# A change to a kernel

A Trainium2 kernel in raw Bass. Each change is traced through the code before it is run; then its result is given, and at the end why.

## The inputs

From the reference program:

~~~python
D_MODEL = 1024
BATCH = 1
SEQ = 256
DEPTH = 2
N_MIXERS = 3
BLOCK = 128
NORM_EPS = 1e-6
SB_HEADS = 16
SB_HEAD_DIM = 64
SB_WIDTH = SB_HEADS * SB_HEAD_DIM
MLA_HEADS = 8
MLA_NOPE_DIM = 128
MLA_ROPE_DIM = 64
MLA_QK_DIM = MLA_NOPE_DIM + MLA_ROPE_DIM
MLA_V_DIM = 128
MLA_Q_RANK = 256
MLA_KV_RANK = 128
MLA_WIDTH = MLA_HEADS * MLA_V_DIM
ROPE_THETA = 10000.0
SWA_HEADS = 16
SWA_KV_HEADS = 4
SWA_GROUP = SWA_HEADS // SWA_KV_HEADS
SWA_HEAD_DIM = 64
SWA_WINDOW = 128
SWA_WIDTH = SWA_HEADS * SWA_HEAD_DIM
DEPTH_2 = 1
GRID_W = 64
CTX_LEN = 256
N_MOD = 6
EPS = 1e-6
NEG_INF = -1e30
D_MIX = D_MODEL
NA_HEAD_DIM = 64
D_NA = D_MIX // 2
NA_HEADS = D_NA // NA_HEAD_DIM
NA_WIN_H = 8
NA_WIN_W = 16
RPB_H = 2 * NA_WIN_H - 1
RPB_W = 2 * NA_WIN_W - 1
D_HY = D_MIX // 4
HY_ORDER = 2
HY_SHORT = 3
HY_EMB = 33
HY_FILT = 64
HY_FAST_DECAY = 0.3
HY_SLOW_DECAY = 1.5
HY_TARGET = 1e-2
D_CF = D_MIX - D_NA - D_HY
CF_KERNEL = 31
D_IN = 3 * D_NA + (HY_ORDER + 1) * D_HY + 2 * D_CF
def setup_inputs(seed=0):
    out = dict(first_inputs(seed))
    for name, value in second_inputs(seed + 1).items():
        if name != "x":
            out[name + "_2"] = value
    return out
def setup_inputs(seed=0):
    import zlib
    import numpy as np
    out = dict(_drawn_inputs(seed))
    spreads = {}
    factors = {'l0_norm': 4.179,
     'l1_norm': 8.0,
     'l1_q_a_norm': 8.0,
     'l1_kv_a_norm': 8.0,
     'l1_q_head_norm': 8.0,
     'l1_k_head_norm': 8.0,
     'ctx_2': 2.844,
     'b_mod_2': 4.706,
     'norm1_g_2': 8.0,
     'norm2_g_2': 28.059,
     'na_rpb_2': 64.0,
     'hy_short_b_2': 21.529,
     'hy_filt_b1_2': 8.0,
     'hy_filt_freq_2': 8.0,
     'hy_filt_b2_2': 8.0,
     'cf_dw_b_2': 64.0,
     'cf_ln_g_2': 200.0,
     'cf_ln_b_2': 200.0,
     'final_norm_g_2': 25.26,
     'cf_dw_w_2': 3.109}
    for name, (base, spread) in spreads.items():
        noise = np.random.default_rng([zlib.crc32(name.encode()), seed]).standard_normal(out[name].shape)
        drawn = base * np.exp(spread * noise) if base else spread * noise
        out[name] = jnp.asarray(drawn.astype(out[name].dtype))
    for name, factor in factors.items():
        out[name] = (out[name] * factor).astype(out[name].dtype)
    return out
~~~

## The kernel

This version passes the check below. Parts that the changes do not touch are left out, as marked.

~~~python
import math
from contextlib import ExitStack
import numpy as np
import concourse.bass as bass
from concourse import mybir
F32 = mybir.dt.float32
F32R = mybir.dt.float32r
ALU = mybir.AluOpType
ACT = mybir.ActivationFunctionType
AX = mybir.AxisListType
T = 256
D = 1024
NEG = -1e30
NSLOT = 6
SLOT = 4096
TWO_PI = 2.0 * math.pi
MAGIC = 1.5 * 2.0 ** 23
COLS = {}
def _cols_layout():
    at = 0
    for name, n in [("l0_norm", 8), ("l1_norm", 8), ("q_a", 2), ("kv_a", 1), ("gq", 1), ("gk", 1),
                    ("b_mod", 48), ("norm1", 8), ("norm2", 8), ("final", 8), ("c", 16),
                    ("sw", 18), ("sb", 6), ("bd", 4), ("cw", 62), ("cb", 2), ("lng", 2), ("lnb", 2), ("four", 16)]:
        COLS[name] = (at, n)
        at += n
    return at
NCOL = _cols_layout()
CONST = {}
KEPT = {"n32": (0, 32), "ident": (32, 128), "iota": (160, 32)}
NKEPT = 192
def _const_layout():
    at = 0
    for name, n in [("nones", 128), ("ntri", 128),
                    ("cap", 128), ("caus", 128), ("cosd", 128), ("sind", 128),
                    ("fwd", 1024), ("nyq", 256), ("inv", 1024)]:
        CONST[name] = (at, n)
        at += n
    return at
NCONST = _const_layout()
def build_program(nc, ins, outs):
    with ExitStack() as ctx:
        _program(nc, ins, outs, ctx)
SEMS = """
ld_x0 ld_x1 ld_x2 ld_x3 ones ld_pc ld_cc ld_hf ld_row ld_ctx ld_crow ld_w0 ld_w1 ld_w2
w0_hi w0_lo w_hi w_lo proj
rms_sq rms_s1 rms_cp rms_s2 rms_rt rms_rc rms_o x_hi x_lo sp_hi sp_lo res
# ... lines 47 to 53 stand in the diff
ml_s ml_mx ml_e ml_r ml_p ml_t ml_tc ml_o ml_u
pad mix nqk nv hc_d cf_d cf_p cf_a cf_m
na_s na_mx na_e na_p na_t na_tc na_o na_u
hy_t hy_tc hy_f hy_m hy_mp hy_i hy_g
rt_p rt_d rt_w rt_a rt_tr rt_h rt_hc rt_top rt_sl rt_gm rt_x rt_xa rt_xd
me_pc me_h1 me_h2 me_h3 me_h4 me_gx me_gt me_sg me_y0 me_y1 me_sp me_sc
out
""".split()
NB = 4
NMOE = NSLOT + 6
def _pairs():
    out = [("l0_w_in", 0, 256), ("l0_w_in", 256, 256)]
    out += [("l0_w_in", a, 512) for a in (512, 1024, 1536, 3072, 3584, 2048, 2560)]
    out += [("l0_w_out", a, 512) for a in (0, 512)]
    out += [("l1_w_in", 0, 448), ("l1_w_in", 448, 512), ("l1_w_in", 960, 512)]
    out += [("l1_w_out", a, 512) for a in (0, 512)]
    out += [("w_in_2", 512, 512), ("w_in_2", 2048, 512), ("w_in_2", 2560, 256)]
    out += [("w_in_2", 1024, 512), ("w_in_2", 1536, 512), ("w_in_2", 0, 512)]
    out += [("w_out_2", a, 512) for a in (0, 512)]
    return out
PAIRS = _pairs()
FIRSTC = [0]
for _p in PAIRS:
    FIRSTC.append(FIRSTC[-1] + _p[2])
FIRST = [0]
for _p in PAIRS:
    FIRST.append(FIRST[-1] + (_p[2] + 255) // 256)
def _chunks():
    out = []
    for p, (_, _, n) in enumerate(PAIRS):
        for a in range(0, n, 256):
            out.append(dict(p=p, a=a, z=min(a + 256, n)))
    return out
CHUNKS = _chunks()
def _stream():
    out = []
    def pair(*ps):
        for p in ps:
            out.extend([("W", p), ("H", p)])
    def mod(*ms):
        out.extend(("M", m) for m in ms)
    pair(0, 1, 2, 3, 4)
    mod(4)
    pair(5, 6)
    mod(5)
    pair(7, 8)
    mod(6)
    pair(9, 10)
    mod(7)
    pair(11, 12)
    mod(8)
    out.append(("Q", 0))
    pair(13)
    mod(0, 1)
# ... lines 108 to 158 left out
def _program(nc, I, O, ctx):
# ... lines 160 to 190 left out
    BB = late1[:, 0:8 * T]
# ... lines 192 to 198 left out
    b16 = nc.alloc_sbuf_tensor_at("b16", [128, 512], mybir.dt.bfloat16, offset=few_at + 4 * (13 * T + 128))
    identb, causb = b16[:, 0:128], b16[:, 128:256]
    capb = b16[:, 256:512].rearrange("p (a t) -> p a t", a=2)
# ... lines 202 to 207 left out
    def c_(name, a=None, b=None):
        t, (at, n) = (KC, KEPT[name]) if name in KEPT else (CC, CONST[name])
        return t[:, at + (a or 0):at + (n if b is None else b)]
# ... lines 211 to 215 left out
    def r_(ap):
        return bass.AP(twins[ap.tensor.name], ap.offset, ap.ap)
    def two(b):
        return bank[b][:, :].rearrange("p (c t) -> p c t", c=2)
    mm = lambda e, o, l, r, st, sp_=True, sk=False: e.matmul(o, l, r, start=st, stop=sp_, skip_group_check=sk)
# ... lines 221 to 229 left out
    bc = lambda c: BB[:, c * T:(c + 1) * T]
# ... lines 231 to 253 left out
    def conv_hi(e, k):
# ... lines 255 to 259 left out
        e.activation(r_(h[:, :, c["a"]:c["z"]]), w[:, :, c["a"]:c["z"]], ACT.Copy).then_inc(s["w_hi"], 1)
    def conv_lo(e, k):
# ... lines 262 to 264 left out
        e.tensor_tensor(r_(w), w, r_(h), ALU.subtract).then_inc(s["w_lo"], 1)
    w0h = lambda u, i: view((u, 0))[:, 2 * i:2 * i + 2, :]
    def conv_hi0(e, i):
# ... lines 268 to 271 left out
        e.activation(r_(w0h("H", i)), w0h("W", i), ACT.Copy).then_inc(s["w0_hi"], 1)
    def conv_lo0(e, i):
        e.wait_ge(s["w0_hi"], i + 1)
        e.tensor_tensor(r_(w0h("W", i)), w0h("W", i), r_(w0h("H", i)), ALU.subtract).then_inc(s["w0_lo"], 1)
    def pe_idle(e, n, b=5):
        for _ in range(n):
            mm(e, bank[b][:, 256:384], c_("ident"), c_("ident"), True, True, True)
    def pe_idle0(e, n):
        e.wait_ge(s["pad"], 1)
        for _ in range(n):
            mm(e, bank[3][:, :], identb, b16[:, :], True, True, True)
# ... lines 283 to 287 left out
    def pe_proj(e, g, hi, lo, ready=None, cs=range(8), first=True, last=True, at=None):
# ... lines 289 to 295 left out
        for n in range(2):
            a = j * 256 + n * 128
            o = bank[pb(g) if at is None else at][:, n * T:(n + 1) * T]
            for c in cs:
# ... lines 300 to 304 left out
                h, l = r_(H[:, c, a:a + 128]), r_(W[:, c, a:a + 128])
                mm(e, o, h, r_(hi(c)), st, part, part)
                mm(e, o, h, r_(lo(c)), False, part, part)
                i = mm(e, o, l, r_(hi(c)), False, part or c == cs[-1], part)
        if last:
            i.then_inc(s["proj"], 1)
    def pe_tok(e, g, hi, lo, ready=None):
# ... lines 312 to 318 left out
        for c in range(8):
            if ready is not None:
                e.wait_ge(s[ready[0]], ready[1](c))
            mm(e, o, r_(hi(c)[:, ts]), r_(H[:, c, :]), c == 0, False)
            mm(e, o, r_(hi(c)[:, ts]), r_(W[:, c, :]), False, False)
            i = mm(e, o, r_(lo(c)[:, ts]), r_(H[:, c, :]), False, c == 7)
# ... lines 325 to 334 left out
    def pe_rms_sum(e, nu, scr):
        b = rms_bank(nu)
        if nu == 0:
            e.wait_ge(s["ones"], 2)
        elif nu >= 2:
            e.wait_ge(s["rms_rt"], ROOTS[nu - 1])
        for c in range(8):
            e.wait_ge(s["rms_sq"], 8 * nu + c + 1)
            i = mm(e, b[32 * (c % 4):32 * (c % 4) + 32, 0:T], c_("n32"), scr(c), c < 4, c >= 4, True)
        i.then_inc(s["rms_s1"], 1)
    def pe_rms_sum4(e, cs):
        if cs[0] == 0:
            e.wait_ge(s["rms_rt"], ROOTS[3])
        for c in cs:
            e.wait_ge(s["rms_sq"], 32 + c + 1)
            i = mm(e, bank[4][32 * (c % 4):32 * (c % 4) + 32, 0:T], c_("n32"), vc(c), c < 4, c >= 2, True)
        if cs[-1] == 5:
            i.then_inc(s["rms_s1"], 1)
    def pe_rms_col(e):
# ... lines 354 to 356 left out
        for t in range(2):
            mm(e, b[:, t:t + 1], nrow(4)[:, t * 128:(t + 1) * 128], c_("n32", 0, 1), t == 0, True, True)
# ... lines 359 to 363 left out
    def pe_rms_all(e, nu):
        b = rms_bank(nu)
        e.wait_ge(s["rms_cp"], nu + 1)
        if nu in (0, 2):
            for t in range(2):
                mm(e, b[:, t:t + 1], nrow(nu)[:, t * 128:(t + 1) * 128], c_("n32", 0, 1), True, True, True)
        mm(e, b[:, T:2 * T], c_("nones"), nrow(nu), True, True, True).then_inc(s["rms_s2"], 1)
# ... lines 371 to 402 left out
    def act_x_hi(e, c, g, hi):
        e.activation(r_(hi(c)), xc(c), ACT.Copy, scale=g(c)).then_inc(s["x_hi"], 1)
    def dve_x_lo(e, sg, c, g, hi, out):
        e.wait_ge(s["x_hi"], 8 * sg + c + 1)
        e.scalar_tensor_tensor(r_(out(c)), xc(c), g(c), r_(hi(c)), ALU.mult, ALU.subtract).then_inc(s["x_lo"], 1)
    def act_h_hi(e, sg, c, hi, out, bias):
        e.wait_ge(s["rms_o"], 8 * (sg - 2) + c + 1)
        e.activation(r_(hi(c)), out(c), ACT.Identity, bias=bias(c)).then_inc(s["x_hi"], 1)
    def dve_h_lo(e, sg, c, hi, out, bias):
        e.wait_ge(s["x_hi"], 8 * sg + c + 1)
        e.scalar_tensor_tensor(r_(out(c)), out(c), bias(c), r_(hi(c)), ALU.add, ALU.subtract).then_inc(s["x_lo"], 1)
    def x_ready(sg):
        return "x_lo", lambda c: 8 * sg + c + 1
    def act_split_u(e, n, c, hi):
        e.activation(r_(hi(c)), uc(c), ACT.Copy).then_inc(s["sp_hi"], 1)
    def dve_split_u(e, n, c, hi):
        e.wait_ge(s["sp_hi"], n + 1)
        e.tensor_tensor(r_(uc(c)), uc(c), r_(hi(c)), ALU.subtract).then_inc(s["sp_lo"], 1)
    sil = BB[:, 1792:2048]
# ... lines 422 to 424 left out
    mtmp = BB[:, 0:512]
# ... lines 426 to 446 left out
    def pe_mod_tr(e):
        e.wait_ge(s["mod_a"], 1)
        for j in range(4):
            k = e.transpose(bank[5][:, j * 128:(j + 1) * 128], mtmp[:, j * 128:(j + 1) * 128], c_("ident"))
        k.then_inc(s["mod_t"], 1)
    def act_mod(e):
        e.wait_ge(s["mod_p"], 4)
        e.activation(mtmp, bank[5][:, :], ACT.Copy).then_inc(s["mod_a"], 1)
# ... lines 455 to 494 left out
    hf_u, hf_k, hf_h = BB[0:64, 1024:1280], BB[0:64, 1280:1536], BB[0:64, 1536:1792]
# ... lines 496 to 527 left out
    def dve_filters(e, step):
        if step in (1, 3):
# ... lines 530 to 535 left out
            e.tensor_scalar(hf_k, hf_k, MAGIC, None, ALU.subtract).then_inc(s["hf_d"], 1)
# ... lines 537 to 543 left out
        elif step in (4, 5):
            t = step - 4
            o2 = lambda a: a.rearrange("p (o c) -> p o c", o=2)
            dcf = BB[:, t * 512:t * 512 + 256].unsqueeze(1).broadcast_to([128, 2, 256])
            dcb = BB[:, t * 512 + 256:t * 512 + 512].unsqueeze(1).broadcast_to([128, 2, 256])
# ... lines 549 to 554 left out
            e.tensor_tensor(diff[:, t, :], summ[:, t, :], hf_tmp, ALU.subtract).then_inc(s["hf_d"], 1)
            e.wait_ge(s["hf_d"], 17 + 4 * t)
            e.tensor_tensor(summ[:, t, :], summ[:, t, :], hf_tmp, ALU.add).then_inc(s["hf_d"], 1)
    def act_filters(e, step):
# ... lines 559 to 563 left out
        elif step >= 6:
            d = step - 6
            e.wait_ge(s["hf_p"], 7 + d)
            e.activation(HF[d][0], bank[6 + d % 2][:, :], ACT.Copy).then_inc(s["hf_a"], 1)
# ... lines 568 to 577 left out
        o = G[:, 512 * j:512 * j + 512]
        e.wait_ge(s["gate_t"], n + 1)
        e.scalar_tensor_tensor(o, tmp, 1.0, o, ALU.add, ALU.mult).then_inc(s["gate"], 1)
    gt0 = lambda j: U[:, 512 * j:512 * j + 512]
    gt1 = lambda j: BB[:, 512 + 512 * (j % 2):1024 + 512 * (j % 2)]
    def dve_residual(e, g, c, scale=None):
        e.wait_ge(s["proj"], g + 1)
        for n in range(2):
            o = bank[pb(g)][:, n * T:(n + 1) * T]
            if scale is None:
                e.tensor_tensor(xc(c + n), o, xc(c + n), ALU.add).then_inc(s["res"], 1)
            else:
                e.scalar_tensor_tensor(xc(c + n), o, scale(c + n), xc(c + n), ALU.mult, ALU.add).then_inc(s["res"], 1)
    sb_e1 = lambda h: R[:, (h % 4) * 384:(h % 4 + 1) * 384] if h >= 4 else (S, U)[h // 2][:, (h % 2 + 2) * 384:(h % 2 + 3) * 384]
    def sb_L(h):
        if h < 4:
            return (S, U)[h // 2][:, (h % 2) * 384:(h % 2 + 1) * 384]
        return hT[:, (h % 6) * 384:(h % 6 + 1) * 384] if h % 6 < 5 else R[:, 1536:1920]
    sb_w = lambda h: S[:, (h % 4) * 384:(h % 4 + 1) * 384]
    sb_b = lambda h: bank[(4, 5, 7, 0, 1, 2)[h % 6]]
    def pe_sb_z(e, i):
        hs = (2 * i, 2 * i + 1)
        e.wait_ge(s["l0_qk"], 5 + i // 2)
        if i >= 3:
            e.wait_ge(s["sb_a"], 2 * i - 4)
        elif i == 0:
            e.wait_ge(s["hf_a"], 7)
            e.wait_ge(s["rms_rt"], ROOTS[1])
            e.wait_ge(s["b16"], 4)
        else:
            e.wait_ge(s["l0_v"], 2 * i - 1)
        q = {h: A[64 * (h % 2):64 * (h % 2) + 64, (h // 2) * T:(h // 2 + 1) * T] for h in hs}
        k_ = {h: A[64 * (h % 2):64 * (h % 2) + 64, (8 + h // 2) * T:(9 + h // 2) * T] for h in hs}
        for h in hs:
            mm(e, sb_b(h)[:, 0:256], k_[h][:, 0:128], q[h], True, True, True)
        for h in hs:
            mm(e, sb_b(h)[:, 256:384], k_[h][:, 128:256], q[h][:, 128:256], False, True, True)
        for h in hs:
            k = mm(e, sb_b(h)[:, 0:384].rearrange("p (a t) -> p a t", a=3)[:, 0:3:2, :], identb, capb, False, True, True)
        k.then_inc(s["sb_z"], 1)
    def dve_sb_z(e, h):
        e.wait_ge(s["sb_z"], h // 2 + 1)
        if h >= 4:
            e.wait_ge(s["sb_L"], h - 3)
        elif h == 2:
            e.wait_ge(s["gate"], 4)
        e.tensor_scalar(sb_e1(h), sb_b(h)[:, 0:384], 30.0, None, ALU.min).then_inc(s["sb_mn"], 1)
    def dve_sb_L(e, h):
        e.wait_ge(s["sb_ln"], 2 * h + 2)
        if h >= 6:
            e.wait_ge(s["sb_c"], h - 5)
        e.tensor_tensor(sb_L(h), sb_e1(h), sb_b(h)[:, 0:384], ALU.max).then_inc(s["sb_L"], 1)
    def act_sb_z(e, h):
        e.wait_ge(s["sb_mn"], h + 1)
# ... lines 632 to 643 stand in the diff
            e.wait_ge(s["sb_o"], (h - 4) // 2 + 1)
        e.activation(sb_w(h), sb_b(h)[:, 0:384], ACT.Exp).then_inc(s["sb_a"], 1)
    def pe_sb_o(e, i):
        hs = (2 * i, 2 * i + 1)
        e.wait_ge(s["sb_a"], 2 * i + 2)
        if i:
            e.wait_ge(s["sb_u"], i)
        else:
            e.wait_ge(s["l0_v"], 4)
        for h in hs:
            mm(e, bank[6][64 * (h % 2):64 * (h % 2) + 64, 0:256], V[:, h * 64:h * 64 + 64], sb_w(h)[:, 0:256], True, True, True)
        for h in hs:
            k = mm(e, bank[6][64 * (h % 2):64 * (h % 2) + 64, 128:256], V[:, 1024 + h * 64:1088 + h * 64], sb_w(h)[:, 256:384], False, True, True)
        k.then_inc(s["sb_o"], 1)
    def dve_sb_o(e, i):
        e.wait_ge(s["sb_o"], i + 1)
        e.wait_ge(s["gate"], i // 2 + 1)
        e.scalar_tensor_tensor(uc(i), bank[6][:, 0:256], 0.5, gc(i), ALU.mult, ALU.mult).then_inc(s["sb_u"], 1)
    lat = [S[:, 0:448], S[:, 448:896]]
    lat_sq = [S[:, 1024:1472], S[:, 1536:1984]]
    latT = v3(R, 3)
    qnT, knT = v3(A, 8), v3(A, 8, T, at=8 * T)
    qrT, krT = v3(hT, 4), v3(hT, 4, T, at=4 * T)
    qt = [S[:, 0:1536], U[:, 0:1536]]
    qrp = [S[:, 1536:2048], U[:, 1536:2048]]
    ktk = [S[:, 0:1024], U[:, 0:1024]]
    krb = [R[:, 5 * T:5 * T + 512], R[:, 7 * T:7 * T + 512]]
    sqb = krb
    ssq, ssk, scq, rk = sm[:, 64:80], sm[:, 80:96], sm[:, 96:112], sm[:, 112:128]
    pe_rope = R[:, 3 * T:3 * T + 128]
    t1 = R[:, 4 * T:4 * T + 64]
    cosd = lambda t: c_("cosd", 64 * t, 64 * t + 64)
    sind = lambda t: c_("sind", 64 * t, 64 * t + 64)
    TURN = (4, 6, 7)
    def wait_turn(e, n):
        if n >= 3:
            e.wait_ge(s[TURN3[n - 3][0]], TURN3[n - 3][1])
    st4 = sm[:, 40:48].rearrange("p (t k) -> p t k", t=2)
    ssl = sm[:, 32:40].rearrange("p (t k) -> p t k", t=2)
    def act_lat_stats(e):
        for t in range(2):
            e.wait_ge(s["lat"], t + 1)
            for k, (a, z) in enumerate(((0, 256), (256, 384), (384, 448))):
                e.activation(lat_sq[t][:, a:z], lat[t][:, a:z], ACT.Square, accum_out=sm[:, 32 + 4 * t + k:33 + 4 * t + k]).then_inc(s["st_a"], 1)
        e.wait_ge(s["st_d"], 2)
        e.activation(st4[:, :, 0:2], st4[:, :, 0:2], ACT.Sqrt).then_inc(s["st_a"], 1)
        e.preload_act_table_set("exp_and_others")
    def dve_lat_stats(e):
        e.wait_ge(s["st_a"], 6)
        e.tensor_scalar(st4[:, :, 0:1], ssl[:, :, 0:1], 1.0 / 256, 1e-6, ALU.mult, ALU.add).then_inc(s["st_d"], 1)
        e.tensor_scalar(st4[:, :, 1:2], ssl[:, :, 1:2], 1.0 / 128, 1e-6, ALU.mult, ALU.add).then_inc(s["st_d"], 1)
        e.wait_ge(s["st_a"], 7)
        e.reciprocal(st4[:, :, 0:2], st4[:, :, 0:2]).then_inc(s["st_d"], 1)
        e.wait_ge(s["st_d"], 3)
        for t in range(2):
# ... lines 699 to 701 left out
    def pe_lat_tr(e):
        for t in range(2):
            e.wait_ge(s["st_d"], 2 * t + 5)
            for j in range(3):
                b, o = (6, j * T) if j < 2 else (7, 0)
                k = e.transpose(bank[b][:, o + t * 128:o + t * 128 + 128], lat[t][:, j * 128:(j + 1) * 128], c_("ident"))
        k.then_inc(s["lt_p"], 1)
    def act_lat_tr(e):
        e.wait_ge(s["lt_p"], 1)
        for j in range(3):
            b, o = (6, j * T) if j < 2 else (7, 0)
            g = p_("q_a", j) if j < 2 else p_("kv_a")
            e.activation(latT[:, j, :], bank[b][:, o:o + T], ACT.Copy, scale=g).then_inc(s["lt_a"], 1)
# ... lines 715 to 737 left out
    def act_uq(e, n):
# ... lines 739 to 743 left out
        e.activation(qt[t][:, g * 384:(g + 1) * 384], b[:, 0:384], ACT.Copy).then_inc(s["uq_sq"], 1)
# ... lines 745 to 781 left out
    def pe_q_tr(e):
        for hp in range(4):
# ... lines 784 to 786 left out
            for n in range(4):
                h, t = 2 * hp + n // 2, n % 2
                k = e.transpose(bank[TURN[(8 + hp) % 3]][:, n * 128:(n + 1) * 128], qt[t][:, h * 192:h * 192 + 128], c_("ident"))
            k.then_inc(s["tr_p"], 1)
    def act_q_tr(e):
        for hp in range(4):
            e.wait_ge(s["tr_p"], hp + 1)
            e.activation(A[:, 2 * hp * T:(2 * hp + 2) * T], bank[TURN[(8 + hp) % 3]][:, :], ACT.Copy, scale=p_("gq")).then_inc(s["tr_a"], 1)
    def pe_qr_tr(e):
        for t in range(2):
            e.wait_ge(s["qr_d"], 5 * t + 5)
            wait_turn(e, 12 + t)
            for n in range(4):
                k = e.transpose(bank[TURN[(12 + t) % 3]][:, n * 128:(n + 1) * 128], qrp[t][:, n * 128:(n + 1) * 128], c_("ident"))
# ... lines 801 to 814 left out
    def act_ukv(e, n):
# ... lines 816 to 820 left out
        e.activation(ktk[t][:, g * 256:(g + 1) * 256].rearrange("p (h d) -> p h d", h=2), bb[:, :, 0:128], ACT.Copy).then_inc(s["uk_sq"], 1)
# ... lines 822 to 854 left out
    def pe_k_tr(e):
        e.wait_ge(s["gate_r"], 6)
        pe_idle(e, 0, 3)
        for t in range(2):
            e.wait_ge(s["kt_d"], t + 1)
            wait_turn(e, 22 + t)
            for n in range(4):
                k = e.transpose(bank[TURN[(22 + t) % 3]][:, n * 128:(n + 1) * 128], krb[t][:, n * 128:(n + 1) * 128], c_("ident"))
# ... lines 863 to 865 left out
        for hp in range(4):
# ... lines 867 to 869 left out
            for n in range(4):
                h, t = 2 * hp + n // 2, n % 2
                k = e.transpose(bank[TURN[(24 + hp) % 3]][:, n * 128:(n + 1) * 128], ktk[t][:, h * 128:h * 128 + 128], c_("ident"))
            k.then_inc(s["tr_p"], 1)
    def act_k_tr(e):
        for t in range(2):
            e.wait_ge(s["tr_p"], 7 + t)
            e.activation(krT[:, :, t * 128:(t + 1) * 128], bank[TURN[(22 + t) % 3]][:, :].rearrange("p (c t) -> p c t", c=4), ACT.Copy).then_inc(s["tr_a"], 1)
        for hp in range(4):
            e.wait_ge(s["tr_p"], 9 + hp)
            e.activation(A[:, (8 + 2 * hp) * T:(10 + 2 * hp) * T], bank[TURN[(24 + hp) % 3]][:, :], ACT.Copy, scale=p_("gk")).then_inc(s["tr_a"], 1)
# ... lines 881 to 884 left out
    def pe_ml_s(e, h):
# ... lines 886 to 890 left out
        if h == 0:
            e.wait_ge(s["tr_d"], 2)
            e.wait_ge(s["b16"], 2)
# ... lines 894 to 931 left out
    def pe_ml_t(e, h):
# ... lines 933 to 936 left out
        for j in range(3):
            k = e.transpose(b[:, j * 128:(j + 1) * 128], p[:, j * 128:(j + 1) * 128], c_("ident"))
        k.then_inc(s["ml_t"], 1)
    def act_ml_t(e, h):
# ... lines 941 to 943 left out
        e.activation(ml_pt(h), bank[(3, 4)[h % 2]][:, 0:384], ACT.Copy).then_inc(s["ml_tc"], 1)
# ... lines 945 to 962 left out
    def act_mix(e, i):
        g = (34, 35, 36, 41, 42)[i]
        e.wait_ge(s["proj"], g + 1)
        if i == 1:
            e.activation(CF[:, :, 15:271], two(pb(g)), ACT.Copy).then_inc(s["mix"], 1)
        elif i == 2:
            e.activation(tg, two(pb(g)), ACT.Tanh, scale=0.5).then_inc(s["mix"], 1)
        else:
            c = (4, 0, 0, 0, 2)[i]
            e.activation(HU[:, c:c + 2, 1:257], two(pb(g)), ACT.Copy).then_inc(s["mix"], 1)
# ... lines 973 to 1003 left out
    def act_nqk(e, i):
        g, c = ((30, 8), (31, 10), (32, 4), (33, 6), (43, 0), (44, 2))[i]
        e.wait_ge(s["proj"], g + 1)
        e.activation(qkT[:, c:c + 2, :], two(pb(g) if i < 5 else 5), ACT.Copy, scale=0.125 if i >= 4 else 1.0).then_inc(s["nqk"], 1)
    def act_nv(e, i):
# ... lines 1009 to 1011 left out
        e.activation(V[:, t * 512:(t + 1) * 512], bank[pb(g)][:, :], ACT.Copy).then_inc(s["nv"], 1)
# ... lines 1013 to 1017 left out
    def pe_hy_t(e, n):
# ... lines 1019 to 1023 left out
        for c in range(2):
            for t in range(2):
                o = bank[6][:, t * 256 + c * 128:t * 256 + c * 128 + 128]
                k = e.transpose(o, hy_z[:, c, t * 128:(t + 1) * 128], c_("ident"))
        k.then_inc(s["hy_t"], 1)
    def act_hy_t(e, n):
        e.wait_ge(s["hy_t"], n + 1)
        e.activation(hy_Z, two(6), ACT.Copy).then_inc(s["hy_tc"], 1)
# ... lines 1032 to 1052 left out
    def pool_hy_mul(e, n):
        e.wait_ge(s["hy_m"], 5 * n + 2)
        e.tensor_tensor(hy_Y[:, 0:2, :], hy_Y[:, 0:2, :], hy_tmp, ALU.subtract).then_inc(s["hy_mp"], 1)
# ... lines 1056 to 1072 left out
    def pe_cf_mean(e):
        e.wait_ge(s["cf_d"], 64)
        for c in range(2):
            k = mm(e, bank[7][:, 0:T], c_("nones"), cy[:, c, :], c == 0, c == 1)
# ... lines 1077 to 1084 left out
    def pe_cf_var(e):
        e.wait_ge(s["cf_a"], 1)
        e.wait_ge(s["hy_m"], 5)
        for c in range(2):
            k = mm(e, bank[6][:, 0:T], c_("nones"), cf8[:, c, :], c == 0, c == 1)
# ... lines 1090 to 1115 left out
    na_bias = lambda h: (BB, CX)[h // 4][:, (h % 4) * 512:(h % 4 + 1) * 512]
# ... lines 1117 to 1120 left out
    def sp_bias(e, i):
        if i == 0:
            e.wait_ge(s["proj"], 39)
        e.dma_start((BB, CX)[i][:, 0:2048], I["rpb"][i]).then_inc(bias_sem[i], 16)
    def pe_na_s(e, i):
# ... lines 1126 to 1140 left out
        for u, h in us.items():
            k = mm(e, na_b(u)[:, 0:256], c_("ident"), na_bias(h)[:, t * 256:(t + 1) * 256], False, True, True)
# ... lines 1143 to 1161 left out
    def pe_na_t(e, i):
        for u in (2 * i, 2 * i + 1):
# ... lines 1164 to 1167 left out
            for j in range(4):
                k = e.transpose(b[:, j * 128:(j + 1) * 128], na_pb(u)[:, j * 128:(j + 1) * 128], c_("ident"))
            k.then_inc(s["na_t"], 1)
    def act_na_t(e, i):
        for u in (2 * i, 2 * i + 1):
# ... lines 1173 to 1175 left out
            e.activation(na_pt(u), bank[3 + u % 2][:, :], ACT.Copy).then_inc(s["na_tc"], 1)
# ... lines 1177 to 1200 left out
    io = c_("iota").unsqueeze(1).broadcast_to([128, 2, 32])
# ... lines 1202 to 1216 left out
    def pe_router_b(e):
        e.wait_ge(s["rt_w"], 3)
        e.wait_ge(s["hy_g"], 8)
        mm(e, bank[6][:, 0:32], c_("nones"), rw_s, True).then_inc(s["rt_p"], 1)
# ... lines 1221 to 1237 left out
    def dve_softmax(e):
# ... lines 1239 to 1245 left out
        e.tensor_tensor(a3, a3, mx[:, 0:2].unsqueeze(2).broadcast_to([128, 2, 16]), ALU.subtract).then_inc(s["rt_d"], 1)
# ... lines 1247 to 1255 left out
    def pe_aff_tr(e):
        e.wait_ge(s["rt_d"], 8)
        for t in range(2):
            k = e.transpose(bank[1][0:16, t * 128:(t + 1) * 128], a3[:, t, :], c_("ident"))
        k.then_inc(s["rt_tr"], 1)
    def pe_tokens(e, ns):
        for n in ns:
# ... lines 1263 to 1265 left out
            for c in range(c0, c0 + 4):
                e.wait_ge(s["res"], 16 + c + 1)
                k = e.transpose(bank[2 + n % 2][:, (c - c0) * 128:(c - c0 + 1) * 128], xc(c)[:, t * 128:(t + 1) * 128], c_("ident"))
            k.then_inc(s["rt_h"], 1)
    def act_tokens(e):
        for n in range(4):
# ... lines 1272 to 1275 left out
            e.activation(V[:, t * 1024 + c0 * 128:t * 1024 + c0 * 128 + 512], bank[2 + n % 2][:, :], ACT.Copy,
# ... lines 1277 to 1292 left out
    def pe_slot_tr(e):
        e.wait_ge(s["rt_top"], 11)
        for t in range(2):
            k = e.transpose(bank[5][:, t * 16:(t + 1) * 16], slot[:, t * 128:(t + 1) * 128], c_("ident")[0:16, 0:16])
# ... lines 1297 to 1474 left out
    def pe_expert_t(e, ex):
# ... lines 1476 to 1478 left out
        for t in range(2):
            k = e.transpose(bank[7][:, t * 128:(t + 1) * 128], gx[:, t * 128:(t + 1) * 128], c_("ident"))
        k.then_inc(s["me_gt"], 1)
    def act_expert_t(e, ex):
# ... lines 1483 to 1485 left out
        e.activation(sg, bank[7][:, 0:256], ACT.Copy).then_inc(s["me_sg"], 1)
# ... lines 1487 to 1527 left out
    def act_expert_y(e, ex, j):
        o, y = y_part(e, ex, j)
        e.activation(o, y, ACT.Copy).then_inc(s["me_y0"], 1)
# ... lines 1531 to 1535 left out
    def pe_out_sum(e, i):
        for c in (2 * i, 2 * i + 1):
            e.wait_ge(s["rms_sq"], 40 + c + 1)
            if c == 0:
                e.wait_ge(s["ones"], 3)
# ... lines 1541 to 1567 left out
    def sp_program(e):
# ... lines 1569 to 1583 left out
        e.dma_start(BB[:, 0:1024], I["decay"]).then_inc(s["ld_hf"], 16)
# ... lines 1585 to 1591 left out
            if u == ("W", 12):
                e.dma_start(rowg[:, :], I["rowg"].broadcast_to([128, 128])).then_inc(s["ld_row"], 16)
                e.dma_start(rw[:, :], I["rw"]).then_inc(s["ld_row"], 16)
            if u == ("W", 21):
                for i in range(2):
                    sp_bias(e, i)
        for q in range(14):
            sp_expert(e, q)
        for k in range(1, 88):
            sp_expert_pair(e, k)
        for q in range(188, 193):
            sp_expert(e, q)
        out_part(e, 0)
        out_part(e, 2)
        e.wait_ge(s["out"], 64)
    def pe_program(e):
        X0 = dict(hi=rc, lo=hc)
        X1 = dict(hi=ah, lo=hc)
        XM = dict(hi=ac, lo=uc)
        XB = dict(XM, ready=("sp_lo", lambda c: c + 1))
        X2 = dict(hi=uc, lo=hc)
        XL = dict(XM, ready=("sp_lo", lambda c: 8 + c + 1))
        XC = dict(hi=bc, lo=cxc)
        XN = dict(hi=gc, lo=uc)
        pe_idle0(e, 16)
        pe_proj(e, 0, ready=x_ready(0), **X0)
        pe_rms_sum(e, 0, vc)
        pe_proj(e, 1, **X0)
        pe_rms_all(e, 0)
        pe_filters(e, 0)
        pe_proj(e, 2, **X0)
        pe_proj(e, 3, **X0)
        pe_proj(e, 4, **X0)
        pe_filters(e, 2)
        pe_proj(e, 5, **X0)
        pe_rms_sum(e, 1, gc)
        pe_proj(e, 6, **X0)
        pe_rms_all(e, 1)
        pe_proj(e, 7, **X0)
        pe_filters(e, 4)
        pe_proj(e, 8, **X0)
        pe_filters(e, 5)
        pe_proj(e, 9, **X0)
        pe_filters(e, 6)
        pe_filters(e, 7)
        pe_proj(e, 10, **X0)
        pe_filters(e, 8)
        pe_proj(e, 11, **X0)
        pe_filters(e, 9)
        pe_tok(e, 12, **X0)
        pe_filters(e, 10)
        pe_sb_z(e, 0)
        pe_tok(e, 13, **X0)
        pe_sb_z(e, 1)
# ... lines 1646 to 1659 stand in the diff
                pe_proj(e, 16, cs=(2, 3, 4), first=False, last=False, **XB)
        pe_proj(e, 16, cs=(5, 6), first=False, last=False, **XB)
        pe_proj(e, 16, cs=(7,), first=False, **XB)
        for g in range(17, 20):
            pe_proj(e, g, **XM)
        e.wait_ge(s["res"], 4)
        pe_tok(e, 20, ready=x_ready(1), **X1)
        pe_rms_sum(e, 2, sc)
        pe_tok(e, 21, **X1)
        pe_rms_all(e, 2)
        pe_proj(e, 22, **X1)
        pe_lat_tr(e)
        pe_proj(e, 23, **X1)
        pe_uq(e)
        pe_proj(e, 24, **X1)
        pe_proj(e, 25, **X1)
        pe_q_tr(e)
        pe_mod(e, 0)
        pe_qr_tr(e)
        pe_mod(e, 1)
        pe_ukv(e)
        pe_mod(e, 2)
        pe_mod(e, 3)
        pe_k_tr(e)
        pe_mod_tr(e)
        for i in range(11):
            if i < 8:
                pe_ml_s(e, i)
            if i == 8:
                e.wait_ge(s["ml_e"], 12)
                pe_proj(e, 26, cs=(0, 1), last=False, **XL)
            if 0 <= i - 2 < 8:
                pe_ml_t(e, i - 2)
            if 0 <= i - 3 < 8:
                pe_ml_o(e, i - 3)
            if i == 9:
                pe_proj(e, 26, cs=(2, 3, 4), first=False, last=False, **XL)
        pe_proj(e, 26, cs=(5, 6), first=False, last=False, **XL)
        pe_proj(e, 26, cs=(7,), first=False, **XL)
        for g in range(27, 30):
            pe_proj(e, g, **XM)
        pe_proj(e, 30, ready=x_ready(2), **XC)
        pe_rms_sum(e, 3, vc)
        pe_rms_all(e, 3)
        pe_proj(e, 31, **XC)
        pe_proj(e, 32, ready=x_ready(3), **X2)
        pe_proj(e, 33, **X2)
        for g in range(34, 37):
            pe_proj(e, g, **X2)
        pe_tok(e, 37, **XC)
        pe_tok(e, 38, **XC)
        pe_tok(e, 39, **X2)
        pe_tok(e, 40, **X2)
        for g in range(41, 44):
# ... lines 1714 to 1791 left out
        pe_out_sum(e, 0)
        pe_scatter(e, 15, 1)
        pe_expert_out(e, 15, 2)
        pe_out_sum(e, 1)
        pe_scatter(e, 15, 2)
        pe_expert_out(e, 15, 3)
        pe_out_sum(e, 2)
        pe_scatter(e, 15, 3)
        pe_out_sum(e, 3)
    def act_program(e):
        done = [1]
        def conv(upto):
            while done[0] < min(upto, len(CHUNKS)):
                conv_hi(e, done[0])
                done[0] += 1
        for i in range(4):
            e.dma_start(v3(xT, 2, at=512 * i), I["xT"][i]).then_inc(s[f"ld_x{i}"], 16)
        e.preload_act_table_set("exp_and_others")
        e.wait_ge(s["ld_pc"], 16)
        for i in range(4):
            conv_hi0(e, i)
            e.wait_ge(s[f"ld_x{i}"], 16)
            for c in range(2 * i, 2 * i + 2):
                act_x_hi(e, c, lambda c: p_("l0_norm", c), rc)
        conv(2)
        for c in range(8):
            act_rms_sq(e, 0, c, xc, vc)
        conv(4)
        act_crow(e)
        act_cvec(e)
        act_rms_root(e, 0)
        conv(6)
        act_filters(e, 1)
        e.wait_ge(s["row_d"], 1)
        e.wait_ge(s["ld_ctx"], 16)
        conv(8)
        for c in range(8):
            act_rms_sq(e, 1, c, cxc, gc)
        act_filters(e, 3)
        conv(10)
        act_rms_root(e, 1)
        conv(12)
        e.wait_ge(s["hf_d"], 22)
        act_gate(e, 0, 0, gt0(0))
        act_gate(e, 1, 1, gt0(1))
        conv(14)
        act_filters(e, 6)
        act_filters(e, 7)
        act_gate(e, 2, 2, gt0(2))
        act_filters(e, 8)
        act_gate(e, 3, 3, gt0(3))
        act_filters(e, 9)
        conv(16)
        e.activation(identb, c_("ident"), ACT.Copy).then_inc(s["b16"], 1)
# ... lines 1846 to 1851 stand in the diff
            p, t = 5 + i // 2, i % 2
            e.wait_ge(s["proj"], g + 1)
            if i == 0:
                wait_col(e, 0)
            e.activation(V[:, t * 1024 + (p - 5) * 512:t * 1024 + (p - 5) * 512 + 512], bank[pb(g)][:, :], ACT.Copy,
                         scale=r_col(0, t, 1)).then_inc(s["l0_v"], 1)
        def act_sb_u(e, c):
            e.wait_ge(s["sb_u"], c + 1)
            act_split_u(e, c, c, ac)
        ev_v(0)
        e.preload_act_table_set("natural_log_exp_and_others")
        act_sb_z(e, 0)
        act_sb_z(e, 1)
        ev_v(1)
        act_sb_z(e, 2)
        conv(18)
        act_sb_z(e, 3)
        ev_v(2)
        ev_v(3)
        for i in range(11):
            if 0 <= i - 2 < 8:
                act_sb_c(e, 2 * i - 4)
                if i == 9:
                    act_sb_u(e, 3)
                    act_sb_u(e, 4)
                act_sb_c(e, 2 * i - 3)
            if i == 7:
                act_sb_u(e, 0)
                act_sb_u(e, 1)
            if i == 8:
                act_sb_u(e, 2)
            if 2 <= i < 8:
                act_sb_z(e, 2 * i)
                act_sb_z(e, 2 * i + 1)
        for c in (5, 6, 7):
            act_sb_u(e, c)
        conv(20)
        for g in range(16, 20):
            if g == 18:
                conv(22)
            for c in (2 * g - 32, 2 * g - 31):
                e.wait_ge(s["res"], c + 1)
                act_x_hi(e, c, lambda c: p_("l1_norm", c), ah)
            for c in (2 * g - 32, 2 * g - 31):
                act_rms_sq(e, 2, c, xc, sc)
        conv(24)
        act_rms_root(e, 2)
        wait_col(e, 2)
        for t in range(2):
            e.wait_ge(s["proj"], 21 + t)
            e.activation(lat[t], bank[(20 + t) % NB][:, 0:448], ACT.Copy, scale=r_col(2, t, 1)).then_inc(s["lat"], 1)
        act_lat_stats(e)
        act_lat_tr(e)
        conv(26)
# ... lines 1906 to 2019 left out
    def dve_program(e):
# ... lines 2021 to 2028 left out
                wait_row(e, 0)
            e.scalar_tensor_tensor(A[:, 2 * g * T:(2 * g + 2) * T].rearrange("p (c t) -> p c t", c=2), two(pb(g)),
                                   0.125 if g < 4 else 1.0, row2(0), ALU.mult, ALU.mult).then_inc(s["l0_qk"], 1)
        for i in range(4):
            conv_lo0(e, i)
            for c in range(2 * i, 2 * i + 2):
                dve_x_lo(e, 0, c, lambda c: p_("l0_norm", c), rc, hc)
        conv(2)
        dve_rms_copy(e, 0)
        conv(4)
        dve_crow(e)
        dve_cvec(e)
        dve_rms_inv(e, 0)
        ev_qk(0)
        conv(6)
        dve_filters(e, 1)
        ev_qk(1)
        ev_qk(2)
        conv(8)
        dve_mod(e, 4, 0)
        ev_qk(3)
        dve_mod(e, 4, 1)
        dve_mod(e, 4, 2)
        ev_qk(4)
        dve_filters(e, 3)
        dve_rms_copy(e, 1)
        dve_mod(e, 4, 3)
        ev_qk(5)
        conv(10)
        ev_qk(6)
        dve_rms_inv(e, 1)
        ev_qk(7)
        dve_filters(e, 4)
        conv(12)
        for j in range(4):
            dve_gate_r(e, 0, 8 + j, j)
            if j == 0:
                dve_filters(e, 5)
            dve_mod(e, 5, j)
            if j:
                dve_gate(e, j - 1, j - 1, gt0(j - 1))
            if j == 2:
                conv(14)
        dve_gate(e, 3, 3, gt0(3))
        conv(16)
        dve_mod(e, 6, 0)
        dve_mod(e, 6, 1)
        wait_filters(e)
        dve_sb_z(e, 0)
        dve_sb_z(e, 1)
        dve_mod(e, 6, 2)
        dve_mod(e, 6, 3)
        dve_sb_z(e, 2)
        dve_sb_z(e, 3)
# ... lines 2083 to 2088 stand in the diff
                dve_sb_z(e, 2 * i + 1)
            if 2 <= i < 9:
                dve_sb_L(e, 2 * i - 2)
                dve_sb_L(e, 2 * i - 1)
            if i == 9:
                for c in (2, 3, 4):
# ... lines 2095 to 2100 stand in the diff
            if i >= 9:
                dve_split_u(e, i - 4, i - 4, ac)
        dve_split_u(e, 7, 7, ac)
        conv(20)
        for g in range(16, 20):
            dve_residual(e, g, 2 * (g - 16))
            if g == 17:
                dve_mod(e, 7, 0)
                dve_mod(e, 7, 1)
                dve_mod(e, 7, 2)
                conv(22)
            for c in (2 * g - 32, 2 * g - 31):
                dve_x_lo(e, 1, c, lambda c: p_("l1_norm", c), ah, hc)
        dve_mod(e, 7, 3)
        conv(24)
        dve_rms_copy(e, 2)
        dve_rms_inv(e, 2)
        dve_lat_stats(e)
        dve_kpe_rope(e)
        dve_gate_r(e, 2, 22, 0)
        conv(26)
        dve_gate_r(e, 2, 23, 1)
        dve_gate(e, 4, 0, gt1(0))
        dve_gate(e, 5, 1, gt1(1))
        for n in range(8):
            dve_uq(e, n)
            if n % 2:
                dve_mod(e, 8, n // 2)
        for t in range(2):
            dve_q_rope(e, t)
        dve_scq(e)
        dve_gate_r(e, 2, 24, 2)
        dve_gate_r(e, 2, 25, 3)
        dve_qr_tr(e)
        dve_gate(e, 6, 2, gt1(0))
        dve_gate(e, 7, 3, gt1(1))
        for n in range(8):
            dve_ukv(e, n)
        dve_rk(e)
        for i in range(3):
            dve_mod(e, 9, i)
        for i in range(11):
            if i < 8:
                dve_ml_max(e, i)
            if 1 <= i < 9:
                dve_ml_norm(e, i - 1)
            if i == 4:
                conv(27)
            if i == 4:
                dve_mod0(e)
                dve_gain(e, 0, 1, 0, "norm1")
                dve_gain(e, 1, 1, 1, "norm1")
            if i == 10:
                dve_split_u(e, 13, 5, ac)
# ... lines 2155 to 2222 left out
            if i in (3, 4, 5, 7):
                conv({3: 42, 4: 43, 5: 44, 7: 45}[i])
            if i == 3:
                dve_cf_norm(e)
            if i == 4:
                dve_cf_inv(e)
            if i == 6:
                dve_cf_gate(e)
            if i == 8:
                dve_split_u(e, 16, 6, gc)
                dve_split_u(e, 17, 7, gc)
                dve_hy_gate(e, 1)
                dve_split_u(e, 18, 4, gc)
                dve_split_u(e, 19, 5, gc)
        for c in range(4):
            dve_split_u(e, 20 + c, c, gc)
        for g in range(45, 49):
            dve_residual(e, g, 2 * (g - 45), lambda c: m_(2, c))
        dve_rms_copy(e, 4)
        dve_raw(e)
        dve_rms_inv(e, 4)
        dve_softmax(e)
        dve_top(e)
        dve_onehot(e, 0)
        dve_gather0(e, 1)
        dve_gather0(e, 3)
        for ex in range(15):
            dve_onehot(e, ex + 1)
            dve_expert_h(e, ex)
            if ex:
                for i in range(4):
                    dve_scatter(e, ex - 1, i)
            dve_gather(e, ex + 1)
            dve_expert_y(e, ex, 1)
        for i in range(4):
            dve_scatter(e, 14, i)
        dve_expert_h(e, 15)
        dve_scatter(e, 15, 0)
        dve_out_gain(e, 0)
        dve_expert_y(e, 15, 1)
        dve_scatter(e, 15, 1)
        dve_out_gain(e, 1)
        dve_scatter(e, 15, 2)
        dve_expert_y(e, 15, 3)
        dve_out_gain(e, 2)
        dve_scatter(e, 15, 3)
        dve_out_gain(e, 3)
        for i in range(4):
            dve_out(e, i)
    def pool_program(e):
        e.memset(b16[:, :], 1.0).then_inc(s["pad"], 1)
        e.memset(c_("n32"), -1.0).then_inc(s["ones"], 1)
        e.memset(c_("nones"), -1.0).then_inc(s["ones"], 1)
        e.memset(epsc, 1e-6).then_inc(s["pad"], 1)
# ... lines 2277 to 2282 stand in the diff
        e.memset(CF[:, :, 0:15], 0.0).then_inc(s["pad"], 1)
        e.memset(CF[:, :, 271:286], 0.0).then_inc(s["pad"], 1)
        pool_hy_mul(e, 0)
        pool_hy_mul(e, 1)
        e.wait_ge(s["rt_p"], 2)
        e.memset(rw[:, 128:256], -1.0).then_inc(s["ones"], 1)
        for ex in range(16):
            pool_expert(e, ex)
    block = ctx.enter_context(nc.Block())
    @block.sync
    def _(eng):
        sp_program(eng)
    @block.gpsimd
    def _(eng):
        pool_program(eng)
    @block.scalar
    def _(eng):
        act_program(eng)
    @block.vector
    def _(eng):
        dve_program(eng)
    @block.tensor
    def _(eng):
        pe_program(eng)
def _constants():
    f = np.float64
    p = np.arange(128)
    c = {}
    c["ident"] = np.eye(128)
    c["ntri"] = -(p[:, None] >= p[None, :]).astype(f)
    c["cap"] = np.where(p[:, None] < p[None, :], 0.0, NEG)
    c["caus"] = np.where(p[None, :] <= p[:, None], 0.0, NEG)
    c["iota"] = np.tile(np.arange(1, 33), (128, 1))
    half = 32
    inv = (np.float32(10000.0) ** (-np.arange(half, dtype=np.float32) / np.float32(half))).astype(np.float32)
    ang = (np.arange(T, dtype=np.float32)[:, None] * inv[None, :]).astype(np.float32).astype(f)
    cos = np.concatenate([np.cos(ang), np.cos(ang)], 1)
    sin = np.concatenate([-np.sin(ang), np.sin(ang)], 1)
    c["cosd"] = np.concatenate([cos[:128], cos[128:]], 1)
    c["sind"] = np.concatenate([sin[:128], sin[128:]], 1)
    s = np.arange(T)
    k = np.arange(T)
    th = 2 * math.pi * ((s[:, None] * k[None, :]) % 512) / 512
    Fre, Fim = np.cos(th), -np.sin(th)
    alt = np.where(s % 2 == 0, 1.0, -1.0)
    Fimn = Fim.copy()
    Fimn[:, 0] = alt
    fw = np.concatenate([Fre, Fimn], 1)
    c["fwd"] = np.concatenate([fw[:128], fw[128:]], 1)
    ny = Fre[:, :128].copy()
    ny[:, 0] = alt
    c["nyq"] = np.concatenate([ny[:128], ny[128:]], 1)
    wt = np.where(k == 0, 1.0, 2.0)[:, None] / 512
    Gre = wt * np.cos(th.T)
# ... lines 2337 to 2341 left out
    for name, (at, n) in CONST.items():
        if name != "nones":
# ... lines 2344 to 2439 left out
~~~

## The check

Each version is built for the chip and then run in the instruction-level simulator with its race detector on. The run must end, and the outputs must be finite and agree with the reference within bounds. A version can fail by a data race, a semaphore race, a deadlock, NaN or inf, wrong values, a read of memory that it has not written, or a refusal by the build. The simulator fills memory that was never written with NaN and refuses most reads of bytes that still belong to an earlier tile. The race detector takes semaphore waits and drains, with what follows from them, as order. Queue order serves between TensorE's matmuls and transposes, except in the row-tile case below; on another engine it does not order a compute instruction's write after an earlier compute instruction's read, whatever the distance. It also counts as data races, when nothing orders them, two engines on one PSUM bank and 32-partition quadrant, reads included; two matmuls from different row tiles of one tiling mode into one bank and quadrant; and two Pool instructions in which different Q7 cores both read or both write the same 16 partitions, the cores being counted from each operand's start partition. A wait on an engine's compute instruction covers its earlier compute instructions. Most reads of SBUF or PSUM bytes last written under another tensor's name are refused, padding included.

## Change 1, to the kernel above

~~~diff
--- before.py
+++ after.py
@@ -47,7 +47,7 @@
 cv_dve cv_act row_a row_d mod_p mod_a mod_t mod_0 mod_d gain
 hf_p hf_d hf_a hf_z
 l0_qk l0_v gate_r gate_t gate
-sb_z sb_mn sb_ln sb_L sb_c sb_a sb_o sb_u
+sb_z sb_mn sb_ln sb_L sb_hi sb_lo sb_c sb_a sb_o sb_u
 b16 lat st_a st_d lt_p lt_a pr_d
 uq_p uq_sq uq_r qr_d sq_d sq_a tr_p tr_a tr_d
 uk_p uk_sq uk_r uk_v rk_d rk_a kt_d
@@ -632,12 +632,26 @@
         e.activation(sb_e1(h), sb_e1(h), ACT.Exp).then_inc(s["sb_ln"], 1)
         e.wait_ge(s["sb_ln"], 2 * h + 1)
         e.activation(sb_e1(h), sb_e1(h), ACT.Ln, bias=1.0).then_inc(s["sb_ln"], 1)
+    sb_H = lambda h: BB[:, (h % 4) * 384:(h % 4 + 1) * 384]
+    def pool_sb_hi(e, h):
+        e.wait_ge(s["sb_L"], h + 1)
+        if h >= 4:
+            e.wait_ge(s["sb_c"], h - 3)
+        e.tensor_copy(r_(sb_H(h)), sb_L(h)).then_inc(s["sb_hi"], 1)
+    def dve_sb_lo(e, h):
+        e.wait_ge(s["sb_hi"], h + 1)
+        e.tensor_tensor(r_(sb_L(h)), sb_L(h), r_(sb_H(h)), ALU.subtract).then_inc(s["sb_lo"], 1)
     def pe_sb_c(e, h):
-        b, L = sb_b(h), sb_L(h)
-        e.wait_ge(s["sb_L"], h + 1)
-        mm(e, b[:, 0:256], c_("ntri"), L[:, 0:256], False, True, True)
-        mm(e, b[:, 128:256], c_("nones"), L[:, 256:384], False, True, True)
-        mm(e, b[:, 256:384], c_("ntri"), L[:, 256:384], False, True, True).then_inc(s["sb_c"], 1)
+        b = sb_b(h)
+        tri, ones = r_(BB[:, 1536:1664]), r_(BB[:, 1664:1792])
+        e.wait_ge(s["sb_lo"], h + 1)
+        if h == 0:
+            e.wait_ge(s["b16"], 6)
+        for L in (r_(sb_H(h)), r_(sb_L(h))):
+            mm(e, b[:, 0:256], tri, L[:, 0:256], False, True, True)
+            mm(e, b[:, 128:256], ones, L[:, 256:384], False, True, True)
+            k = mm(e, b[:, 256:384], tri, L[:, 256:384], False, True, True)
+        k.then_inc(s["sb_c"], 1)
     def act_sb_c(e, h):
         e.wait_ge(s["sb_c"], h + 1)
         if h >= 4:
@@ -1646,14 +1660,14 @@
         pe_tok(e, 14, **X0)
         pe_tok(e, 15, **X0)
         for i in range(11):
+            if 2 <= i < 8:
+                pe_sb_z(e, i)
             if 0 <= i - 2 < 8:
                 pe_sb_c(e, 2 * i - 4)
                 if i == 9:
                     e.wait_ge(s["sb_a"], 11)
                     pe_proj(e, 16, cs=(0, 1), last=False, **XB)
                 pe_sb_c(e, 2 * i - 3)
-            if 2 <= i < 8:
-                pe_sb_z(e, i)
             if 0 <= i - 3 < 8:
                 pe_sb_o(e, i - 3)
             if i == 9:
@@ -1846,6 +1860,8 @@
         e.activation(causb, c_("caus"), ACT.Copy).then_inc(s["b16"], 1)
         for t in range(2):
             e.activation(capb[:, t, :], c_("cap"), ACT.Copy).then_inc(s["b16"], 1)
+        e.activation(r_(BB[:, 1536:1664]), c_("ntri"), ACT.Copy).then_inc(s["b16"], 1)
+        e.activation(r_(BB[:, 1664:1792]), c_("nones"), ACT.Copy).then_inc(s["b16"], 1)
         act_filters(e, 10)
         def ev_v(i):
             g = 12 + i
@@ -2083,6 +2099,8 @@
         dve_sb_L(e, 0)
         dve_sb_L(e, 1)
         conv(18)
+        dve_sb_lo(e, 0)
+        dve_sb_lo(e, 1)
         for i in range(11):
             if 2 <= i < 8:
                 dve_sb_z(e, 2 * i)
@@ -2095,6 +2113,9 @@
                     dve_split_u(e, c, c, ac)
             if 0 <= i - 3 < 8:
                 dve_sb_o(e, i - 3)
+            if 2 <= i < 9:
+                dve_sb_lo(e, 2 * i - 2)
+                dve_sb_lo(e, 2 * i - 1)
             if i == 8:
                 dve_split_u(e, 0, 0, ac)
                 dve_split_u(e, 1, 1, ac)
@@ -2277,6 +2298,8 @@
         e.memset(c32, 32.0).then_inc(s["pad"], 1)
         e.wait_ge(s["hf_a"], 5)
         e.memset(KB[0:1, 0, :], 0.0).then_inc(s["hf_z"], 1)
+        for h in range(16):
+            pool_sb_hi(e, h)
         e.wait_ge(s["proj"], 30)
         e.memset(HU[:, :, 0:1], 0.0).then_inc(s["pad"], 1)
         e.memset(HU[:, :, 257:258], 0.0).then_inc(s["pad"], 1)
~~~

### Trace

1. The diff, hunk by hunk.
   - SEMS gains `sb_hi` and `sb_lo`.
   - New helpers: `sb_H(h)` is BB[:, 384*(h%4)...], so BB 0:1536. `pool_sb_hi` copies L to H. `dve_sb_lo` makes L -= H in place. `pe_sb_c` now does six F32R matmuls into `sb_b(h)`, with tri/ones in BB 1536:1792.
   - PE loop: `pe_sb_z(e, i)` moves ahead of `pe_sb_c` for i = 2..7.
   - ACT: two more `b16` increments (5 and 6) with the tri/ones copies.
   - DVE: `dve_sb_lo` 0 and 1 after `conv(18)`, then 2i-2 and 2i-1 after `dve_sb_o(e, i - 3)`.
   - Pool: sixteen `pool_sb_hi` between the `hf_z` memset and the `proj` 30 wait.

2. What lives in BB 1536:1792 when ACT writes it? `hf_h` is BB[0:64, 1536:1792]. ACT passed `e.wait_ge(s["hf_d"], 22)` earlier. The increment after the wait on 17+4t = 21 is number 22, the end of `dve_filters(5)`, which consumes the last product of the filter hidden layer. The bodies of `pe_filters` are left out, but steps from 6 on take the `summ`/`diff` results. `sil` starts at 1792, just past the region. The write is free.

3. Sources of these copies. `c_("ntri")` and `c_("caus")` are both in CC, and the passing ACT code reads `caus` just before; how the load is split is not shown. `c_("nones")` is a Pool memset, `ones` = 2. Has ACT any order after it? PE waits `ones` 2 in `pe_rms_sum(0)`, and the root that ACT takes afterwards depends on PE's sums, so the order follows through PE. The later wait of PE is `b16` 6 at h = 0, after both copies. The other `b16` waits (4 and 2) count the same first increments, all by ACT, so no count has two meanings.

4. What lives in BB 0:1536 when Pool first writes? Decay is in 0:1024, `hf_u`/`hf_k` in 1024:1536. `pool_sb_hi(0)` waits `sb_L` 1. That is DVE after `wait_filters` and all its filter work. `sb_L` 1 also needs `sb_ln` 2 from ACT, and `sb_z` 1 from PE, which stands after `pe_filters(10)`. A wait on an engine's compute instruction covers its earlier compute instructions, so every filter reader on the three engines is finished. Is `mtmp` (BB 0:512) used in this phase? The shown uses are `act_mod`/`pe_mod_tr`, deep in layer 1. `dve_mod(4, ...)` already ran while decay and the `hf_` tiles were live, so its scratch cannot be there.

5. Reuse of H, four slots. For h = 4: Pool waits `sb_c` 1, i.e. `pe_sb_c(0)` complete, which itself waited `sb_lo` 1. Both readers of slot 0 are finished. For h = 15: `sb_c` 12 means head 11 is done, same slot 3. After the loop, `gt1(0)` at BB 512:1024 is written only after ACT passed `sb_c` 16.

6. L in place. `dve_sb_L(h)` writes plain; Pool reads plain after `sb_L` h+1; DVE waits `sb_hi` h+1, which carries `sb_L` h+1, so its own read-after-write is ordered. It writes through `r_`, and PE reads through `r_` after `sb_lo`. Names agree everywhere. Does a later write hit a late reader?
   - h = 0 and 1: `sb_w(0)` overwrites S 0:384 after `sb_c` 1; `sb_w(1)` after `sb_c` 2.
   - h = 2 and 3: L is U 0:384 and 384:768. `dve_sb_o(0)` writes U 0:256 after `sb_o` 1. PE issues c(2) and c(3) before o(0) at i = 3, so those reads are finished, with Pool's and DVE's below them.
   - h = 10 reuses hT slot 4 of head 4: the wait is `sb_c` 5. h = 11 reuses R 1536:1920: `sb_c` 6.

7. `r_` looks up `twins`. late1 serves `bc`, hT serves `hc`, R serves `rc`, U serves `uc`, all through `r_` already. For S no `r_` use is printed; the twins table is left out. This stays an open but unproven point.

8. PE order and banks. `pe_sb_z(i)` writes the banks of heads 2i-6 and 2i-5. Its wait is `sb_a` 2i-4.
   - i = 2: banks 1 and 2, wait `l0_v` 3; `ev_v(2)` needs only `pe_tok` 14, and ACT's z(3) before it needs DVE z(3), which stands ahead of the loop. This does not need c(0).
   - i = 3: banks 4 and 5, `sb_a` 2, from c(0) and c(1) at i = 2.
   - i = 7: banks of heads 8 and 9, `sb_a` 10; c(9) was issued at i = 6. Moving z ahead of c(2i-4) therefore asks only for heads already issued.

9. Does the new chain deadlock? General trip i on DVE:
   - z(2i) needs PE z(i), hence act c(2i-5), hence lo(2i-5), done at DVE trip i-2.
   - L(2i-2) needs act z(2i-2), which stands behind act c(2i-5).
   - `dve_sb_o(i-3)` needs PE o(i-3), behind c(2i-3), hence lo(2i-3), done at trip i-1.
   - lo(2i-1) needs Pool hi(2i-1), hence `sb_c` 2i-4, PE trip i-1.

   First trip, i = 2: lo(2) and lo(3) need no `sb_c`. lo(0) waits behind `conv(18)`, whose ACT half follows only z(2); DVE z(2) is earlier. Last trips: lo(14) and lo(15) run at DVE i = 8; PE i = 9 takes c(14), then `sb_a` 11 and `sp_lo` 2, whose splits 0 and 1 follow lo(15) at DVE i = 8. lo(15) needs `sb_c` 12, from PE i = 7. No cycle appears.

10. Pool. It waits `hf_a` 5 and emits `hf_z` first, so the filter path keeps its source. Its later memsets of HU and CF follow `proj` 30, far past `sb_hi` 16. All copies start at partition 0, so each Q7 core keeps its own 16 partitions, and no PSUM operand is involved.

11. Arithmetic. The old group used F32 L; now hi + lo in F32R against -1 and 0, which are exact. Each matmul has `start` False onto the z group, as before; columns 128:256 and 256:384 receive both passes. `ones` and `tri` match the old weights. All six have 128 rows, one row tile, so the tiling rule is not touched. The residue rounding is far below the bounds. DVE subtracts two SBUF inputs that start in the same quadrant, so the hang rule of the Trainium skill's VectorE page, on instructions with no wait between them, does not apply.

12. Weighing. No fault was found in the printed lines. The riskiest access is Pool's overwrite of H and DVE's overwrite of L. They are closed by `e.wait_ge(s["sb_c"], h - 3)` and `e.wait_ge(s["sb_hi"], h + 1)`. What remains is the unseen twin of S and the hidden filter scratch. The forecast is a pass.

Verdict before the run: it passes the check (chance of passing: 80 in 100).

### Result

The version passed the check. It also gave the right result on a Trainium2 chip.

## Why change 1 passed

A near version read memory that it had not written, or went out of bounds:

~~~text
RuntimeError: Attempt to read data for sbuf tensor late1_r_55 (id: 19) accessed memory that's potentially conflicting with
  - late1 (line 163, 
~~~

From that version to this one:

~~~diff
--- before.py
+++ after.py
@@ -644,6 +644,8 @@
     def pe_sb_c(e, h):
         b = sb_b(h)
-        tri, ones = r_(c_("ntri")), r_(c_("nones"))
+        tri, ones = r_(BB[:, 1536:1664]), r_(BB[:, 1664:1792])
         e.wait_ge(s["sb_lo"], h + 1)
+        if h == 0:
+            e.wait_ge(s["b16"], 6)
         for L in (r_(sb_H(h)), r_(sb_L(h))):
             mm(e, b[:, 0:256], tri, L[:, 0:256], False, True, True)
@@ -1859,4 +1861,6 @@
         for t in range(2):
             e.activation(capb[:, t, :], c_("cap"), ACT.Copy).then_inc(s["b16"], 1)
+        e.activation(r_(BB[:, 1536:1664]), c_("ntri"), ACT.Copy).then_inc(s["b16"], 1)
+        e.activation(r_(BB[:, 1664:1792]), c_("nones"), ACT.Copy).then_inc(s["b16"], 1)
         act_filters(e, 10)
         def ev_v(i):
~~~

The easiest place to break was the constant operands of the new F32R matmuls. `r_` gives the same bytes under a twin tensor's name, and the stated check refuses most reads of bytes last written under another name. `c_("nones")` is written by Pool's plain `e.memset(c_("nones"), -1.0)`, and `c_("ntri")` is read plain elsewhere.

The near version used `r_(c_("ntri")), r_(c_("nones"))` and was refused: a read of `late1_r_55` met bytes of `late1`. The message does not name the instruction. It is likely the first tri matmul, with CC lying in `late1`; CC's definition is not printed.

This version has ACT read both constants plain and write `r_(BB[:, 1536:1664])` and `r_(BB[:, 1664:1792])`. These are the fifth and sixth `b16` increments, and PE waits `e.wait_ge(s["b16"], 6)` at h = 0. So the names match and the order holds.

H and L follow the same rule: Pool writes `r_(sb_H(h))`, DVE rewrites `r_(sb_L(h))`, and PE reads both after `sb_lo`. The naming rule comes from the check and the message, not from a skill page. The pass and the correct chip result are both reported. The near version on a chip is not run.

The trace in hindsight. The forecast was right. Steps 3 and 6 come nearest to the cause: step 3 counts `b16` to 6 and orders PE after both copies, and step 6 matches the twin names of L. Neither asks why tri and ones are copied into BB, and step 12 ranks the overwrites of H and L as riskiest, while the near version broke on the name of a constant. Recounted and correct: `sb_c` 12 for h = 15, `sb_c` 5 and 6 for h = 10 and 11, `sb_a` 10 at i = 7. Steps 2 and 4 lean on left-out filter and `dve_mod` bodies, and step 7 on the unseen twins table. The pass settles these for the checker, including that S has a twin.

To carry over. When a matmul operand moves to an F32R twin view, check each operand, constants included, for a last write under that twin's name and a wait that covers that write before the first read.
